# A change to a kernel

A Trainium2 kernel in Tile. Each change is traced through the code before it is run; then its result is given, and at the end why.

## The inputs

From the reference program:

~~~python
D_MODEL = 2048
BATCH = 1
SEQ = 256
DEPTH = 1
HEAD_DIM = 128
MIX_WIDTH = D_MODEL
FOURIER_WIDTH = MIX_WIDTH // 4
ATTN_WIDTH = MIX_WIDTH - FOURIER_WIDTH
N_Q_HEADS = ATTN_WIDTH // HEAD_DIM
GQA_GROUP = 3
N_KV_HEADS = N_Q_HEADS // GQA_GROUP
KV_WIDTH = N_KV_HEADS * HEAD_DIM
FOURIER_GROUP_DIM = 128
N_FOURIER_GROUPS = FOURIER_WIDTH // FOURIER_GROUP_DIM
IN_WIDTH = ATTN_WIDTH + 2 * KV_WIDTH + FOURIER_WIDTH
WINDOW = 128
BLOCK = 128
D_FF = ((8 * D_MODEL // 3 + 127) // 128) * 128
CONV_WIDTH = 3
EPS = 1e-6
NEG_INF = -1e30
kernel_name = "hybrid_window_gqa_fnet_convffn_block"
_drawn_inputs = setup_inputs
def setup_inputs(seed: int = 0) -> dict:
    key = jax.random.key(seed)
    ks = jax.random.split(key, 16)
    f32 = jnp.float32
    x = jax.random.normal(ks[0], (BATCH, SEQ, D_MODEL), f32)
    norm1_g = 1.0 + 0.02 * jax.random.normal(ks[1], (D_MODEL,), f32)
    w_in = jax.random.normal(ks[2], (D_MODEL, IN_WIDTH), f32) * D_MODEL ** -0.5
    sink = 0.5 * jax.random.normal(ks[3], (N_Q_HEADS,), f32)
    w_fourier = jax.random.normal(ks[4], (N_FOURIER_GROUPS, FOURIER_GROUP_DIM, FOURIER_GROUP_DIM), f32) * FOURIER_GROUP_DIM ** -0.5
    attn_out_g = 1.0 + 0.02 * jax.random.normal(ks[5], (ATTN_WIDTH,), f32)
    fourier_out_g = 1.0 + 0.02 * jax.random.normal(ks[6], (FOURIER_WIDTH,), f32)
    w_out = jax.random.normal(ks[7], (MIX_WIDTH, D_MODEL), f32) * MIX_WIDTH ** -0.5
    norm2_g = 1.0 + 0.02 * jax.random.normal(ks[8], (D_MODEL,), f32)
    w_up = jax.random.normal(ks[9], (D_MODEL, 2 * D_FF), f32) * D_MODEL ** -0.5
    dw_w = jax.random.normal(ks[10], (CONV_WIDTH, 1, D_FF), f32) * CONV_WIDTH ** -0.5
    dw_b = 0.02 * jax.random.normal(ks[11], (D_FF,), f32)
    w_down = jax.random.normal(ks[12], (D_FF, D_MODEL), f32) * D_FF ** -0.5
    normf_g = 1.0 + 0.02 * jax.random.normal(ks[13], (D_MODEL,), f32)
    return {"x": x, "norm1_g": norm1_g, "w_in": w_in, "sink": sink, "w_fourier": w_fourier,
            "attn_out_g": attn_out_g, "fourier_out_g": fourier_out_g, "w_out": w_out,
            "norm2_g": norm2_g, "w_up": w_up, "dw_w": dw_w, "dw_b": dw_b, "w_down": w_down,
            "normf_g": normf_g}
def setup_inputs(seed=0):
    import zlib
    import numpy as np
    out = dict(_drawn_inputs(seed))
    spreads = {}
    factors = {'attn_out_g': 4.24,
     'fourier_out_g': 7.13,
     'norm2_g': 4.707,
     'dw_b': 6.794,
     'normf_g': 2.775}
    for name, (base, spread) in spreads.items():
        noise = np.random.default_rng([zlib.crc32(name.encode()), seed]).standard_normal(out[name].shape)
        drawn = base * np.exp(spread * noise) if base else spread * noise
        out[name] = __import__('jax').numpy.asarray(drawn.astype(out[name].dtype))
    for name, factor in factors.items():
        out[name] = (out[name] * factor).astype(out[name].dtype)
    return out
~~~

## The kernel

This version passes the check below. Parts that the changes do not touch are left out, as marked.

~~~python
from contextlib import ExitStack
import concourse.bass as bass
import concourse.tile as tile
from concourse import mybir
from concourse._compat import with_exitstack
from concourse.masks import make_identity
F32 = mybir.dt.float32
F32R = mybir.dt.float32r
AF = mybir.ActivationFunctionType
ALU = mybir.AluOpType
P = 128
D = 2048
S = 256
NK = D // P
HD = 128
NH = 12
NKV = 4
GQA = 3
NG = 4
AW = NH * HD
FW = NG * P
DFF = 5504
NF = DFF // P
EPS = 1e-6
WINDOW = 128
FAR = 1e32
WARM = 10
V_G1, V_G2, V_GA, V_GF, V_DW, V_DB, V_SINK = 0, 16, 32, 44, 48, 177, 220
V_N = 232
def slopes():
    def pow2(n):
        start = 2.0 ** (-8.0 / n)
        return [start ** (i + 1) for i in range(n)]
    return pow2(8) + pow2(16)[0::2][: NH - 8]
QK_ORDER = []
for _g in range(NKV):
    QK_ORDER += [("k", _g)] + [("q", _g * GQA + _i) for _i in range(GQA)]
OPENING = {("q", 1): 4, ("q", 7): 4, ("q", 10): 4}
OPENING.update({("k", g): 4 for g in range(NKV)})
N_U, N_V, N_QK = 0, 4, 8
N_OUT = N_QK + len(QK_ORDER)
OUT_ORDER = [(0, 0), (1, 0), (0, 1), (1, 1), (0, 3), (0, 2), (1, 3), (1, 2)]
OUT_ORDER += [(c, k) for c in (2, 3) for k in range(4)]
GROUPS = [list(range(4))] + [list(range(k, k + 8)) for k in range(4, 36, 8)]
LATE = list(range(36, 40))
LAST = list(range(40, NF))
SETS = [(0, 2)] + [(g, c) for g in range(1, len(GROUPS)) for c in range(2)]
FIRST_SET, LAST_SET = {0: SETS[0], 1: SETS[0]}, {0: SETS[-2], 1: SETS[-1]}
PRODUCTS = {
# ... lines 50 to 53 left out
PATTERNS = ["uuu" + "su" + "suu" * 6] + ["uuu" + "su" * 13 + "s"] * 3
PATTERNS += ["uuu" + "su" * 11 + "lslslsl"]
def ff_items():
    def ups(tiles):
        return [(kind, j) for j in tiles for kind in ("gate", "val")]
    def products(g):
        return [("product", *s, p) for s in SETS if s[0] == g for p in PRODUCTS[s[1]]]
    items = ups(GROUPS[0])
    for g, pattern in enumerate(PATTERNS):
        end = g == len(GROUPS) - 1
        todo = {
            "u": ups(LATE + LAST if end else GROUPS[g + 1]),
            "s": products(g),
            "l": [("down", 0, c) for c in range(4)] if end else [],
        }
        items += [todo[c].pop(0) for c in pattern]
        assert not any(todo.values())
    return items + [("last", c) for c in range(4)]
@with_exitstack
# ... lines 73 to 81 left out
    w_up: bass.AP,
    w_down: bass.AP,
    w_down_late: bass.AP,
    w_down_last: bass.AP,
    normf_g: bass.AP,
    c_pos: bass.AP,
    c_chan: bass.AP,
    c_rel: bass.AP,
    out: bass.AP,
):
    nc = tc.nc
    SL = slopes()
    ctx.enter_context(tc.manual_schedule())
    base = ctx.enter_context(tc.tile_pool(name="base", bufs=1))
    wp = ctx.enter_context(tc.tile_pool(name="wp", bufs=1))
    dram = ctx.enter_context(tc.tile_pool(name="dram", bufs=1, space=bass.MemoryType.DRAM))
    mm = ctx.enter_context(tc.tile_pool(name="mm", bufs=4, space=bass.MemoryType.PSUM))
    dn = ctx.enter_context(tc.tile_pool(name="dn", bufs=4, space=bass.MemoryType.PSUM))
    def f32(ap):
        return ap.bitcast(F32)
    def in_turn(ap):
        return ap.rearrange("p (a e) -> p e a", a=2)
    def by_parity(ap):
        return ap.rearrange("p (e a) -> p a e", a=2)
    def from_halves(t, q):
        return t.rearrange("p (a q e) -> p q e a", a=2, q=2)[:, q]
    def bank(pool, name):
        return pool.tile([P, 512], F32, tag=pool.name, name=name)
    units = [(None, 2048, "first")] * N_V
    units += [(w_in[i - N_V], 2048, "first" if i < N_QK else "still") for i in range(N_V, 24)]
    units += [(w_out[i], 2048, "moving") for i in range(16)]
    n_front = len(units)
    items, up_index = ff_items(), {}
    FIRST_PRODUCT = min(n for n, it in enumerate(items) if it[0] == "product")
    for n, it in enumerate(items):
        if it[0] == "product":
            continue
        up_index[n] = len(units)
        if it[0] in ("gate", "val"):
            form = "still" if n < FIRST_PRODUCT else "thirds"
            units.append((w_up[2 * it[1] + (it[0] == "val")], 2048, form))
        elif it[0] == "down":
            units.append((w_down_late[4 * it[1] + it[2]], 2048, "product"))
        else:
            units.append((w_down_last[it[1]], 512 * len(LAST), "product"))
    RAW = 3
    raws, halves = {}, {}
    PLACES = {"still": (0, 16), "thirds": (0, 32), "first": (16, 16), "moving": (0, 0), "product": (28, 28)}
    def parts_tile(name, place):
        t = wp.tile([P, 2 * 2048 + 128], F32R, tag="parts", name=name, bufs=3)
        oh, ol = PLACES[place]
        return t[:, oh : oh + 2048], t[:, 2048 + ol : 4096 + ol]
    def load(i):
        if i < len(units) - 1 and i not in raws:
            src, n, _ = units[i]
            raws[i] = wp.tile([P, 2048], F32, tag="raw", name=f"raw{i}", bufs=RAW)
            nc.sync.dma_start(raws[i][:, 0:n], src)
    def split(i):
        if i >= len(units):
            return
        _, n, place = units[i]
        raw = raws[i][:, 0:n]
        hi, lo = (t[:, 0:n] for t in parts_tile(f"parts{i}", place))
        nc.scalar.activation(hi, raw, AF.Copy)
        nc.vector.tensor_tensor(lo, raw, f32(hi), ALU.subtract)
        halves[i] = hi, lo
        load(i + RAW)
        load_more(i + RAW)
    KS = S + 512
    front = ctx.enter_context(ExitStack())
    fr = front.enter_context(tc.tile_pool(name="front", bufs=1))
    u_raw = fr.tile([P, NK + NK * KS], F32, tag="u_raw", name="u_raw")
    g1 = u_raw[:, 0:NK]
    def load_u(k, n):
        s = slice(NK + k * KS if k else 0, NK + (k + n) * KS)
        nc.sync.dma_start(u_raw[:, s], u_in[:, s])
    U_LOADS = [1] * 6 + [2] * 5
    for n, size in enumerate(U_LOADS):
        load_u(sum(U_LOADS[:n]), size)
    vec = base.tile([P, V_N], F32, tag="vec", name="vec")
    xs = [base.tile([P, 2, 512], F32, tag=f"xs{c}", name=f"xs{c}") for c in range(4)]
    for i in range(RAW):
        load(N_V + i)
        for c in (0, 1) if i == 0 else (2, 3) if i == 1 else ():
            nc.sync.dma_start(xs[c], x[:, :, c * 512 : (c + 1) * 512])
    warm = base.tile([P, 2], F32, tag="warm", name="warm")
    nc.vector.memset(warm, 0.0)
    nc.scalar.activation(warm[:, 0:1], warm[:, 1:2], AF.Copy)
    ones = base.tile([P, P], F32, tag="ones", name="ones")
    nc.gpsimd.memset(ones, 1.0)
    half_pow = base.tile([P, 2], F32, tag="half_pow", name="half_pow")
    nc.gpsimd.memset(half_pow, -0.5)
    ident = base.tile([P, P], F32, tag="ident", name="ident")
    make_identity(nc, ident)
    ps = bank(dn, "ps_warm")
    for _ in range(WARM):
        nc.tensor.matmul(ps[:, 0:P], ones, ones, start=True, stop=True)
    def split_scaled(dst, src, g):
        hi, lo = dst
        nc.scalar.activation(hi, src, AF.Copy, scale=g)
        nc.vector.scalar_tensor_tensor(lo, src, g, f32(hi), ALU.mult, ALU.subtract)
    def hi_lo(t):
        return (t[:, q * S : (q + 1) * S].rearrange("p (a e) -> p a e", a=2) for q in range(2))
    def lo_by_half(t):
        t = t.rearrange("p (a q e) -> p q a e", a=2, q=2)
        return t[:, 0], t[:, 1]
    hT = []
    for c in range(4):
        t = base.tile([P, 4, 512], F32R, tag=f"hT{c}", name=f"hT{c}")
        hT.append(t)
    def hk(k):
        return hT[k // 4][:, k % 4, :]
    def block(t, part, b, halves):
        o = b * S + part * P if halves else part * S + b * P
        return t[:, o : o + P]
    ps_u = [bank(mm, f"ps_u{b}") for b in range(2)]
    def u_weights(k, n):
        if k % 4 == 0:
            halves[k // 4] = parts_tile(f"parts{k // 4}", "first")
        q = k % 4
        hi, lo = (t[:, 512 * q : 512 * (q + n)] for t in halves[k // 4])
        hi, lo = (t.rearrange("p (k f) -> p k f", f=512) for t in (hi, lo))
        raw = u_raw[:, NK + k * KS : NK + (k + n) * KS]
        raw = raw.rearrange("p (k f) -> p k f", f=KS)[:, :, S:KS]
# ... lines 206 to 211 left out
    def u_tokens(k):
        o = NK + k * KS
        raw = u_raw[:, o : o + S].rearrange("p (a e) -> p a e", a=2)
        split_scaled(lo_by_half(hk(k)), raw, g1[:, k : k + 1])
    def u_products(k):
        hi, lo = (t[:, k % 4 * 512 : (k % 4 + 1) * 512] for t in halves[k // 4])
        for n, (part, w) in enumerate([(0, hi), (1, hi), (0, lo)]):
            for b in range(2):
                nc.tensor.matmul(
                    ps_u[b], block(hk(k), part, b, True), in_turn(w),
                    start=k == 0 and n == 0, stop=k == NK - 1 and n == 2,
                )
    k = 0
    for size in U_LOADS:
        if k:
            u_tokens(k)
# ... lines 228 to 237 left out
    cat_pool = pa.enter_context(tc.tile_pool(name="cat", bufs=16))
    ph = pa.enter_context(tc.tile_pool(name="pa", bufs=1))
    chan = cat_pool.tile([P, 512], F32, tag="cat", name="chan")[:, 0 : 2 * P]
    wfs = cat_pool.tile([P, FW], F32, tag="cat", name="wfs")
    pos = cat_pool.tile([P, 512], F32, tag="cat", name="pos")
    Gs = [cat_pool.tile([P, FW], F32, tag="cat", name=f"G{c}") for c in range(2)]
    pos_hi = cat_pool.tile([P, 512], F32R, tag="cat", name="pos_hi")
    pos_lo = cat_pool.tile([P, 512], F32R, tag="cat", name="pos_lo")
    rel = cat_pool.tile([P, 512], F32, tag="cat", name="rel")
    chan_hl, wfs_hi, wfs_lo = (
        cat_pool.tile([P, 512], F32R, tag="cat", name=n) for n in ("chan_hl", "wfs_hi", "wfs_lo")
# ... lines 249 to 252 left out
    def load_more(i):
        if i == N_V + RAW:
            nc.sync.dma_start(vec[:, NK:V_N], vecs[:, NK:V_N])
            nc.sync.dma_start(rel, c_rel)
    def vcol(o, n=1):
        return vec[:, o : o + n]
    def rstd_of(ssq, width, name, n=2, r=None):
        var = base.tile([P, n], F32, tag="var" + name, name="var" + name)
        nc.vector.tensor_scalar(var, ssq, 1.0 / width, EPS, ALU.mult, ALU.add)
        if r is None:
            r = base.tile([P, n], F32, tag="rstd" + name, name="rstd" + name)
        nc.gpsimd.tensor_tensor(r, var, half_pow[:, 0:n], ALU.pow)
        return r
    def row_ssq(parts, t, c, b, name):
        junk = wp.tile([P, 512], F32, tag="junk", name=f"junk{name}{c}{b}")
        nc.scalar.activation(
            junk, t[:, b, :], AF.Square, accum_out=parts[:, b, c : c + 1]
        )
    def spread_diagonals(r, name):
        dgs = []
        for b in range(2):
            dg = base.tile([P, P], F32, tag=f"diag{b}", name=f"diag{name}{b}")
            nc.vector.tensor_scalar(dg, ident, r[:, b : b + 1], None, ALU.mult)
            dgs.append(dg)
        return dgs
    def spread_sums(dgs, name):
        ps = bank(dn, "ps_spread" + name)
        for b in range(2):
            nc.tensor.matmul(
                ps[:, b * P : (b + 1) * P], ones, dgs[b], start=True, stop=True
            )
        return ps
    def spread(r, dst, name):
        ps = spread_sums(spread_diagonals(r, name), name)[:, :S]
        nc.vector.tensor_copy(by_parity(dst), ps.rearrange("p (a e) -> p a e", a=2))
    def moving_weights(hi, lo, n, kk, act, b, ps, first, last, q0=0, halves=False):
        for q, k in enumerate(kk, q0):
            ah, al = (block(act(k), part, b, halves) for part in range(2))
            wh, wl = (in_turn(w[:, q * n : (q + 1) * n]) for w in (hi, lo))
            nc.tensor.matmul(ps, ah, wh, start=first and q == q0, stop=False)
            nc.tensor.matmul(ps, al, wh, start=False, stop=False)
            nc.tensor.matmul(
                ps, ah, wl, start=False, stop=last and q == q0 + len(kk) - 1
            )
    def still_weights(hi, lo, ps, kk, lag=0):
        todo = [("hi", k) for k in kk[: lag + 1]]
        for n, k in enumerate(kk):
            todo.append(("lo", k))
            todo += [("hi", q) for q in kk[lag + 1 + n : lag + 2 + n]]
        for part, k in todo:
            h = hT[k // 4][:, k % 4, :]
            s = slice(k * P, (k + 1) * P)
            if part == "hi":
                nc.tensor.matmul(ps, hi[:, s], in_turn(h), start=k == 0, stop=False)
            else:
                nc.tensor.matmul(
                    ps[:, 0:S], lo[:, s], in_turn(h)[:, 0:P], start=False, stop=k == NK - 1
                )
    def still_thirds(hi, lo, ps):
        for k in range(NK):
            h = hT[k // 4][:, k % 4, :]
            s = slice(k * P, (k + 1) * P)
            for n, (w, part) in enumerate([(hi, 0), (hi, 1), (lo, 0)]):
                nc.tensor.matmul(
                    ps[:, 0:S], w[:, s], in_turn(h)[:, part * P : (part + 1) * P],
                    start=k == 0 and n == 0, stop=k == NK - 1 and n == 2,
                )
    later = []
    def step(i, ahead=2):
        todo, later[:] = list(later), []
        for g in todo:
            next(g, None)
        split(i + ahead)
        for g in todo:
            for _ in g:
                pass
    before, beside, behind = {}, {}, {}
    def at(when, i, f, *a):
        when.setdefault(i, []).append((f, a))
    def run(when, i):
        for f, a in when.pop(i, []):
            f(*a)
    def unit(i, work):
        run(before, i)
        work(*halves.pop(i))
        run(beside, i)
        step(i)
        run(behind, i)
    split(4)
    split(5)
    ssq1 = base.tile([P, 2, 4], F32, tag="ssq1", name="ssq1")
    r1 = base.tile([P, 2], F32, tag="rstd1", name="rstd1")
    rq_neg = ph.tile([P, 2], F32, tag="rq_neg", name="rq_neg")
    rq_pos = ph.tile([P, 2], F32, tag="rq_pos", name="rq_pos")
    rq_inv = ph.tile([P, 2], F32, tag="rq_inv", name="rq_inv")
    sink_neg = ph.tile([P, NH], F32, tag="sink_neg", name="sink_neg")
    def token_sums(c):
        for b in range(2):
            row_ssq(ssq1, xs[c], c, b, "a")
    def token_scales():
        tot1 = base.tile([P, 2], F32, tag="tot1", name="tot1")
        nc.vector.tensor_reduce(tot1, ssq1, mybir.AxisListType.X, ALU.add)
        rstd_of(tot1, D, "1", r=r1)
    def query_scales():
        nc.vector.tensor_scalar(rq_neg, r1, -(HD**-0.5), None, ALU.mult)
        nc.vector.tensor_scalar(rq_pos, r1, HD**-0.5, None, ALU.mult)
        nc.vector.reciprocal(rq_inv, rq_pos)
    def rows_out(hi, lo, ps):
        for b in range(2):
            r = r1[:, b : b + 1]
            nc.scalar.activation(hi[:, b, :], ps[b], AF.Copy, scale=r)
            nc.vector.scalar_tensor_tensor(
                lo[:, b, :], ps[b], r, f32(hi[:, b, :]), ALU.mult, ALU.subtract
            )
    def row_parts(name):
        return [
            ph.tile([P, 2, FW], F32R, tag=f"{name}_{p}", name=f"{name}_{p}")
            for p in ("hi", "lo")
        ]
    u_hi, u_lo = row_parts("u")
    v_hi, v_lo = row_parts("v")
    r1b = ph.tile([P, S], F32, tag="r1b", name="r1b")
    for c in range(4):
        at(beside if c < 2 else behind, 4, token_sums, c)
    at(behind, 4, token_scales)
    at(beside, 5, rows_out, u_hi, u_lo, ps_u)
    at(behind, 5, query_scales)
    def key_scales():
        row = dram.tile([1, S], F32, tag="row", name="row1")
        nc.gpsimd.dma_start(row[0].rearrange("(p b) -> p b", p=P), r1)
        nc.gpsimd.dma_start(r1b, row[0].partition_broadcast(P))
    at(behind, 5, key_scales)
    cat = {}
    def feature_out(ps, slot, g, sq, first):
        t = cat_pool.tile([P, 512], F32R, tag="cat", name=f"cat{slot}")
        split_scaled(hi_lo(t), ps, g)
        cat[slot] = t
        one = sq if first else ph.tile([P, S], F32, tag="sq1", name=f"sq{slot}", bufs=1)
        nc.scalar.activation(one.rearrange("p (a e) -> p a e", a=2), ps, AF.Square)
        if not first:
            nc.gpsimd.tensor_tensor(sq, sq, one, ALU.add)
    sums, r_af = {}, {}
    def total(sq, part):
        ps = bank(dn, "ps_tot" + part)
        for b in range(2):
            nc.tensor.matmul(
                ps[:, b : b + 1], sq[:, b * P : (b + 1) * P], ones[:, 0:1],
                start=True, stop=True,
            )
        sums[part] = ps
    def total_scale(part, width):
        r_af[part] = rstd_of(sums.pop(part)[:, 0:2], width, part)
    held = {}
    def fourier_parts():
        for t, lo in ((chan_hl[:, 0 : 2 * P], chan_hl[:, 2 * P :]), (wfs_hi, wfs_lo)):
            src = chan if lo is not wfs_lo else wfs
            nc.scalar.activation(t, src, AF.Copy)
            nc.vector.tensor_tensor(lo, src, f32(t), ALU.subtract)
    def fourier_positions():
        nc.scalar.activation(pos_hi, pos, AF.Copy)
        nc.vector.tensor_tensor(pos_lo, pos, f32(pos_hi), ALU.subtract)
    def fourier_weights():
        for part in range(2):
            ps = held["g", part] = bank(dn, f"ps_g{part}")
            for n, (o, w) in enumerate([(0, wfs_hi), (2 * P, wfs_hi), (0, wfs_lo)]):
                a = chan_hl[:, o + part * P : o + (part + 1) * P]
                nc.tensor.matmul(ps, a, in_turn(w), start=n == 0, stop=n == 2)
    def fourier_weights_out():
        for part in range(2):
            nc.scalar.activation(Gs[part], held.pop(("g", part)), AF.Copy)
    H = S // 2
    us = []
    def fourier_rows():
        for g in range(NG):
            ps = held["f", g] = bank(dn, f"ps_f{g}")
            for b in range(2):
                for n, (u, w) in enumerate(
                    [(u_hi, pos_hi), (u_hi, pos_lo), (u_lo, pos_hi)]
                ):
                    nc.tensor.matmul(
                        ps[:, 0:S], u[:, b, g * P : (g + 1) * P], from_halves(w, b),
                        start=b == 0 and n == 0, stop=b == 1 and n == 2,
                    )
    def fourier_rows_out():
        for g in range(NG):
            t = ph.tile([P, 512], F32, tag="sc", name=f"uf{g}", bufs=4)[:, 0:S]
            if g % 2:
                nc.scalar.activation(t, held.pop(("f", g))[:, 0:S], AF.Copy)
            else:
                nc.vector.tensor_copy(t, held.pop(("f", g))[:, 0:S])
            us.append(t)
    sq_f = ph.tile([P, S], F32, tag="sqf", name="sq_f")
    def fourier_channels(g):
        ps = held["y", g] = bank(dn, f"ps_y{g}")
        for part, o, n in ((0, 0, H + 1), (1, H + 1, H - 1)):
            nc.tensor.matmul(
                ps[:, o : o + n], Gs[part][:, g * P : (g + 1) * P],
                us[g][:, o : o + n], start=True, stop=True,
            )
    def fourier_channels_copy(g):
        h = held["h", g] = ph.tile([P, S], F32, tag="tmp", name=f"yh{g}", bufs=2)
        nc.scalar.activation(h, held.pop(("y", g))[:, 0:S], AF.Copy)
    def fourier_channels_join(g):
        h = held.pop(("h", g))
        y = held["y", g] = ph.tile([P, S], F32, tag="add", name=f"y{g}", bufs=2)
        nc.vector.tensor_tensor(y[:, 1:H], h[:, 1:H], h[:, H + 1 : S], ALU.add)
        nc.vector.tensor_tensor(
            y[:, H + 1 : S], h[:, H - 1 : 0 : -1], h[:, S - 1 : H : -1], ALU.subtract
        )
        nc.vector.tensor_copy(y[:, 0 : H + 1 : H], h[:, 0 : H + 1 : H])
    def fourier_channels_out(g):
        y = by_parity(held.pop(("y", g)))
        feature_out(y, NH + g, vcol(V_GF + g), sq_f, g == 0)
    def distances():
        for b in range(2):
            s = slice(b * S, (b + 1) * S)
            nc.vector.tensor_scalar(rel[:, s], rel[:, s], rq_inv[:, b : b + 1], None, ALU.mult)
        nc.vector.tensor_scalar(sink_neg, vcol(V_SINK, NH), -1.0, None, ALU.mult)
    at(beside, 6, fourier_parts)
    at(beside, 5, fourier_positions)
    at(before, 8, fourier_weights)
    at(beside, 8, fourier_weights_out)
    at(before, 7, fourier_rows)
    at(beside, 7, fourier_rows_out)
    at(beside, 8, lambda: rows_out(v_hi, v_lo, ps_v))
    at(behind, 8, distances)
    def fourier_channels_steps():
        for g in range(NG):
            i = 9 + g
            at(beside, i, fourier_channels_copy, g)
            at(beside, i + 1, fourier_channels_join, g)
            at(behind, i + 1, fourier_channels_out, g)
        at(beside, 15, total_scale, "f", FW)
    ps_v = [bank(mm, f"ps_v{b}") for b in range(2)]
    for c in range(4):
        def work(hi, lo):
            for b in range(2):
                moving_weights(
                    hi, lo, 512, range(4 * c, 4 * c + 4), hk, b, ps_v[b], c == 0, c == 3,
                    halves=True,
                )
        unit(N_V + c, work)
    qk_sb, st = {}, {}
    sq_a = ph.tile([P, S], F32, tag="sq", name="sq_a")
    def qk_out(kind, h, ps):
        tmp = ph.tile([P, S], F32, tag="tmp", name=f"tmp_{kind}{h}", bufs=2)
        nc.scalar.activation(tmp, ps[:, S : 2 * S], AF.Copy)
        add = ph.tile([P, S], F32, tag="add", name=f"add_{kind}{h}", bufs=2)
        nc.vector.tensor_tensor(add, ps[:, 0:S], tmp, ALU.add)
        if kind == "k":
            nc.vector.tensor_tensor(add, add, r1b, ALU.mult)
        st["add", kind, h] = add
    def qk_parts(kind, h):
        add = st.pop(("add", kind, h))
        t = ph.tile([P, 512], F32R, tag=f"{kind}T", name=f"{kind}T{h}", bufs=2)
        if kind == "k":
            hi, lo = (
                t.rearrange("p (a q b r) -> p q a b r", a=2, q=2, b=2)[:, q] for q in range(2)
# ... lines 511 to 514 left out
        else:
            split_scaled(hi_lo(t), by_parity(add), -1.0 / float(SL[h]))
        qk_sb[kind, h] = t
    def scores(h):
        ps = st["s", h] = bank(dn, f"ps_s{h}")
        qT, kT = qk_sb.pop(("q", h)), qk_sb["k", h // GQA]
        for b in range(2):
            for n, (qo, part) in enumerate([(0, 0), (0, 1), (S, 0)]):
                nc.tensor.matmul(
                    ps[:, b * S : (b + 1) * S],
                    qT[:, qo + b * P : qo + (b + 1) * P],
                    from_halves(kT, part),
                    start=n == 0,
                    stop=n == 2,
                )
    def scores_out(h):
        ps = st.pop(("s", h))
        sc = ph.tile([P, 512], F32, tag="sc", name=f"sc{h}", bufs=4)
        mx = ph.tile([P, 2], F32, tag="mx", name=f"mx{h}", bufs=2)
        neg = ph.tile([P, 2], F32, tag="neg", name=f"neg{h}", bufs=2)
# ... lines 535 to 541 left out
        nc.vector.tensor_scalar(neg, neg, sink_neg[:, h : h + 1], None, ALU.min)
        st["sc", h] = sc, neg
    def exps(h):
        sc, neg = st["sc", h]
        sm = ph.tile([P, 2], F32, tag="sm", name=f"sm{h}", bufs=2)
        ex = ph.tile([P, 2], F32, tag="ex", name=f"ex{h}", bufs=2)
        for b in range(2):
            s = slice(b * S, (b + 1) * S)
            nc.scalar.activation(
                sc[:, s], sc[:, s], AF.Exp, scale=rq_pos[:, b : b + 1],
                bias=neg[:, b : b + 1], accum_out=sm[:, b : b + 1],
            )
        nc.scalar.activation(ex, neg, AF.Exp, bias=vcol(V_SINK + h))
        st["sc", h] = sc, sm, ex
    def weigh(h):
        sc, sm, ex = st["sc", h]
        nc.vector.tensor_tensor(sm, sm, ex, ALU.add)
        nc.vector.reciprocal(ex, sm)
        for b in range(2):
            s = slice(b * S, (b + 1) * S)
            nc.vector.tensor_scalar(sc[:, s], sc[:, s], ex[:, b : b + 1], None, ALU.mult)
    def turn(h):
        ps = st["t", h] = bank(dn, f"ps_t{h}")
        sc = st.pop(("sc", h))[0]
        for sb in range(2):
            for b in range(2):
                nc.tensor.transpose(
                    ps[:, b * S + sb * P : b * S + (sb + 1) * P],
                    sc[:, b * S + sb * P : b * S + (sb + 1) * P],
                    ident,
                )
    def turn_out(h):
        ps = st.pop(("t", h))
        pt = [
            ph.tile([P, 512], F32R, tag=f"pt{q}", name=f"pt{q}{h}", bufs=2)
            for q in range(2)
        ]
        nc.scalar.activation(pt[0], ps, AF.Copy)
        nc.vector.tensor_tensor(pt[1], ps, f32(pt[0]), ALU.subtract)
        st["p", h] = pt
    def values(h):
        g = h // GQA
        pt = st.pop(("p", h))
        ps = st["o", h] = bank(dn, f"ps_o{h}")
        for sb in range(2):
            for n, (v, q) in enumerate([(v_hi, 0), (v_hi, 1), (v_lo, 0)]):
                nc.tensor.matmul(
                    ps[:, 0:S],
                    v[:, sb, g * HD : (g + 1) * HD],
                    from_halves(pt[q], sb),
                    start=sb == 0 and n == 0,
                    stop=sb == 1 and n == 2,
                )
    def values_out(h):
        ps = by_parity(st.pop(("o", h))[:, 0:S])
        feature_out(ps, h, vcol(V_GA + h), sq_a, h == 0)
    slot_of = {kh: N_QK + n for n, kh in enumerate(QK_ORDER)}
    for i in range(N_QK, N_OUT + 8):
        heads = {i - s: h for (kind, h), s in slot_of.items() if kind == "q"}
        new = [kh for kh, s in slot_of.items() if i - s == 1]
        if i - 9 in range(NG):
            at(before, i, fourier_channels, i - 9)
        if 5 in heads:
            at(before, i, values, heads[5])
        if 4 in heads:
            at(before, i, turn, heads[4])
        if i == 15:
            at(before, i, total, sq_f, "f")
        if 2 in heads:
            at(before, i, scores, heads[2])
        if 3 in heads:
            at(beside, i, weigh, heads[3])
        for kind, h in new:
            at(beside, i, lambda k=kind, h=h: qk_out(k, h, st.pop(("ps", k, h))))
        if 4 in heads:
            at(beside, i, turn_out, heads[4])
        for kind, h in new:
            at(beside, i, qk_parts, kind, h)
        if 5 in heads:
            at(beside, i, values_out, heads[5])
        if 2 in heads:
            at(beside, i, scores_out, heads[2])
            at(behind, i, exps, heads[2])
    fourier_channels_steps()
    for n, (kind, h) in enumerate(QK_ORDER):
        def work(hi, lo):
            ps = st["ps", kind, h] = bank(mm, f"ps_{kind}{h}")
            still_weights(hi, lo, ps, range(NK), lag=OPENING.get((kind, h), 0))
        unit(N_QK + n, work)
    hT2 = []
    ssq2 = base.tile([P, 2, 4], F32, tag="ssq2", name="ssq2")
    added = set()
    def out_add(c, part, ps):
        for b in range(2):
            xb = xs[c][:, b, :]
            nc.vector.scalar_tensor_tensor(
                xb, ps[b], r_af[part][:, b : b + 1], xb, ALU.mult, ALU.add
            )
    def out_sums(c):
        for b in range(2):
            row_ssq(ssq2, xs[c], c, b, "b")
    def out_post(c, part, ps):
        out_add(c, part, ps)
        yield
        out_sums(c)
    def turn_x(c):
        turn_x_out(c, turn_x_in(c))
    def turn_x_in(c):
        pss = []
        for q2 in range(2):
            ps = bank(dn, f"ps_x{c}{q2}")
            for q in range(2):
                for b in range(2):
                    k4 = 2 * q2 + q
                    nc.tensor.transpose(
                        ps[:, q * S + b * P : q * S + (b + 1) * P],
                        xs[c][:, b, k4 * P : (k4 + 1) * P],
# ... lines 659 to 662 left out
    def turn_x_out(c, pss):
        t = base.tile([P, 4, 512], F32R, tag=f"hT{c}", name=f"hU{c}")
        for k4 in range(4):
            ps = pss[k4 // 2][:, k4 % 2 * S : (k4 % 2 + 1) * S]
            ps = ps.rearrange("p (a e) -> p a e", a=2)
            split_scaled(lo_by_half(t[:, k4, :]), ps, vcol(V_G2 + 4 * c + k4))
        hT2.append(t)
    at(before, N_OUT + 6, total, sq_a, "a")
    at(beside, N_OUT + 6, total_scale, "a", AW)
    ps_a = {}
    for n, (c, kq) in enumerate(OUT_ORDER):
        i = N_OUT + n
        def work(hi, lo):
            if kq == 0:
                ps_a[c] = [bank(mm, f"ps_a{c}{b}") for b in range(2)]
            if kq == 3:
                ps_a[c, "f"] = [bank(dn, f"ps_ff{c}{b}") for b in range(2)]
            ps = ps_a[c] if kq < 3 else ps_a[c, "f"]
            for b in range(2):
                moving_weights(
                    hi, lo, 512, range(4 * kq, 4 * kq + 4), cat.get, b, ps[b],
                    kq in (0, 3), kq in (2, 3),
                )
        unit(i, work)
        if kq >= 2:
# ... lines 688 to 691 left out
            if n == len(OUT_ORDER) - 1:
                later.append(out_post(c, part, ps))
                continue
            at(behind if (c, kq) == (0, 2) else beside, i + 1, out_add, c, part, ps)
            if last:
                at(behind, i + 1, out_sums, c)
                at(before, i + 2, lambda c=c: st.update({("x", c): turn_x_in(c)}))
                at(beside, i + 2, lambda c=c: turn_x_out(c, st.pop(("x", c))))
    pa.close()
    assert not (before or beside or behind), (before, beside, behind)
    fp = ctx.enter_context(tc.tile_pool(name="fp", bufs=2))
    hT[:] = hT2
    r2b = fp.tile([P, S], F32, tag="r2b", name="r2b", bufs=1)
    parts = {}
    gate_out, sums_of, act = {}, {}, {}
    def scaled_sum(ps, name, whole):
        add = fp.tile([P, S], F32, tag="fadd", name=f"fa_{name}", bufs=3)
# ... lines 709 to 716 left out
        tmp = fp.tile([P, 512], F32, tag="ftmp", name=f"ft_{name}", bufs=1)[:, 0:S]
# ... lines 718 to 721 left out
    def add_scaled(xb, u, b):
        nc.vector.scalar_tensor_tensor(xb, u, r2[:, b : b + 1], xb, ALU.mult, ALU.add)
    def gate_conv(j):
        ga = sums_of.pop(f"g{j}")
        w = [vcol(V_DW + 3 * j + i) for i in range(3)]
        cv = fp.tile([P, S], F32, tag="cv", name=f"cv{j}")
        nc.scalar.activation(cv, ga, AF.Identity, bias=vcol(V_DB + j), scale=w[1])
        nc.vector.scalar_tensor_tensor(
            cv[:, 1:S], ga[:, 0 : S - 1], w[0], cv[:, 1:S], ALU.mult, ALU.add
        )
        nc.vector.scalar_tensor_tensor(
            cv[:, 0 : S - 1], ga[:, 1:S], w[2], cv[:, 0 : S - 1], ALU.mult, ALU.add
        )
        gate_out[j] = cv
    def gate_gelu(j):
        cv = gate_out[j]
        nc.scalar.activation(cv, cv, AF.Gelu)
    def val_mult(j):
        va, ge = sums_of.pop(f"v{j}"), gate_out.pop(j)
        if j >= LATE[0]:
            if j == LAST[-1]:
                act[j] = fp.tile([P, 512], F32R, tag="ftmp", name=f"act_{j}", bufs=1)
            elif j % 2 == 0:
                pair = fp.tile([P, 2, 512], F32R, tag="va", name=f"act_{j}", bufs=3)
# ... lines 746 to 751 left out
        if q == 0:
            parts[g, k] = fp.tile([P, 4, S], F32, tag="va", name=f"va{g}k{k}", bufs=3)
        o = parts[g, k][:, q, :].rearrange("p (a e) -> p a e", a=2)
        nc.vector.tensor_tensor(o, by_parity(va), by_parity(ge), ALU.mult)
    def act_parts(j):
        (hi, lo), va = hi_lo(act[j]), by_parity(sums_of.pop(j))
        nc.scalar.activation(hi, va, AF.Copy)
        nc.vector.tensor_tensor(lo, va, f32(hi), ALU.subtract)
    PLACE = {"P1": (0, 0), "P2": (1, 0), "N4": (1, 1)}
    PLACE.update({"N5": (1, 1), "P6": (0, 0), "P7": (0, 1), "N3": (1, 0)})
    def block_of(g, name):
        k, t = PLACE[name]
        return parts[g, k][:, 0 : len(GROUPS[g]) // 2, t * P : (t + 1) * P]
    def operand(g, name):
        o = fp.tile([P, 2, 4, P], F32R, tag=f"op_{name}", name=f"op_{name}", bufs=1)
        o = o[:, :, 0 : len(GROUPS[g]) // 2]
        a = block_of(g, name)
        nc.scalar.activation(o[:, 0], a, AF.Copy)
        nc.vector.tensor_tensor(o[:, 1], a, f32(o[:, 0]), ALU.subtract)
        parts[name] = o
    def operand_sums(g, half):
        a00, a10, a01, a11 = (block_of(g, n) for n in ("P1", "P7", "P2", "N4"))
        tt = nc.vector.tensor_tensor
        if half == 0:
            tt(a11, a10, a11, ALU.subtract)
            tt(a10, a00, a10, ALU.subtract)
        else:
            tt(a00, a11, a00, ALU.subtract)
            tt(a01, a00, a01, ALU.add)
    ring, ring_tiles = [(g, c, w) for g, c in SETS for w in "abdc"], {}
    ring_next = [0]
    def weights_of(g, c, w):
        return w_down[SETS.index((g, c)) * 4 + "abcd".index(w)]
    def ring_load():
        if ring_next[0] < len(ring):
            key = ring[ring_next[0]]
            ring_next[0] += 1
            ring_tiles[key] = fp.tile([P, 2048], F32, tag="rawd", name="rawd%d%d%s" % key)
            nc.sync.dma_start(ring_tiles[key], weights_of(*key))
    pending = []
    def split_product(g, c, p):
        raw = {w: ring_tiles.get((g, c, w)) for w in "abcd"}
# ... lines 794 to 806 left out
        elif p == "N4":
            pending.append(lambda: first_sums(*SETS[SETS.index((g, c)) + 1]))
    def load_last():
        i = len(units) - 1
        raws[i] = fp.tile([P, 2048], F32, tag="sumw", name=f"raw{i}", bufs=1)
        nc.sync.dma_start(raws[i][:, 0 : units[i][1]], units[i][0])
    def first_sums(g, c):
        a, b = ring_tiles[g, c, "a"], ring_tiles[g, c, "b"]
        x = ring_tiles["x"] = fp.tile([P, 2048], F32, tag="sumw", name=f"sumw{g}{c}", bufs=1)
        nc.vector.tensor_tensor(x, a, b, ALU.add)
        nc.gpsimd.dma_start(b, weights_of(g, c, "d"), accum_op=ALU.add)
    def split_item(n):
        if n >= len(items):
            return
        it = items[n]
        if n in up_index:
            split(up_index[n])
            if pending:
                pending.pop(0)()
        else:
            while pending:
                pending.pop(0)()
            split_product(*it[1:])
    def ff_step(n):
        todo, later[:] = list(later), []
        for f in todo:
            next(f, None)
        run(beside, n)
        split_item(n + 2)
        for f in todo:
            for _ in f:
                pass
        run(behind, n)
    def up_posts(n, kind, j, ps):
        if kind == "gate":
            at(beside, n + 1, scaled_sum, ps, f"g{j}", n >= FIRST_PRODUCT)
            at(beside, n + 2, gate_conv, j)
            at(behind, n + 2, gate_gelu, j)
        else:
            at(beside, n + 1, scaled_sum, ps, f"v{j}", n >= FIRST_PRODUCT)
            at(beside, n + 2, val_mult, j)
            ends = [n for n, tiles in enumerate(GROUPS) if j == tiles[-1]]
            if ends:
                g = ends[0]
                at(behind, n + 1, operand, g, "P1")
                at(behind, n + 2, operand, g, "N4")
                at(behind, n + 3, operand_sums, g, 0)
                at(behind, n + 4, operand, g, "P7")
                at(behind, n + 4, operand, g, "P2")
                at(behind, n + 5, operand_sums, g, 1)
                at(behind, n + 5, operand, g, "N5")
                at(behind, n + 6, operand, g, "N3")
                at(behind, n + 7, operand, g, "P6")
            if j >= LATE[0]:
                at(behind, n + 2, act_parts, j)
    held = {(c, p): bank(dn, f"ps_{p}_{c}") for c in range(2) for p in ("P1", "N5")}
    Z = {
        (c, p): fp.tile([P, 512], F32, tag=f"z_{p}{c}", name=f"z_{p}{c}", bufs=1)
        for c in range(2)
        for p in ("P6", "P7")
    }
    def product_out(g, c, p, ps):
        tt = nc.vector.tensor_tensor
        if p in ("P6", "P7"):
            z = Z[c, p]
            if g == 0:
                nc.scalar.activation(z, ps, AF.Copy)
            else:
                tt(z, ps, z, ALU.add)
        else:
            n, t = {"P2": (0, 0), "N3": (1, 0), "N4": (0, 1)}[p]
            add_scaled(xs[2 * n + c][:, t, :], ps, t)
    def shared_out(c):
        p1, n5, u, p7 = held[c, "P1"], held[c, "N5"], Z[c, "P6"], Z[c, "P7"]
        x00, x10, x01, x11 = (xs[2 * n + c][:, t, :] for n in range(2) for t in range(2))
        w = wp.tile([P, 512], F32, tag="junk", name=f"sum01_{c}")
# ... lines 883 to 892 left out
        add_scaled(x11, w, 1)
    def by_parts(ps, o, hi, lo, first, last, tiles, step, at):
        for p in range(tiles):
            s = slice(p * step + at, p * step + at + 512)
            wh, wl = in_turn(hi[:, s]), in_turn(lo[:, s])
            end = last and p == tiles - 1
            nc.tensor.matmul(ps, o[:, 0, p, :], wh, start=first and p == 0, stop=False)
            nc.tensor.matmul(ps, o[:, 1, p, :], wh, start=False, stop=False)
            nc.tensor.matmul(ps, o[:, 0, p, :], wl, start=False, stop=end)
    def down_out(c, pss):
        for b in range(2):
            add_scaled(xs[c][:, b, :], pss[b], b)
    ssq3 = base.tile([P, 2, 5], F32, tag="ssq3", name="ssq3")
    def square_sum(c, b, part, o, n):
        junk = wp.tile([P, 512], F32, tag="junk", name=f"junkc{c}{b}{part}")
        nc.scalar.activation(
            junk[:, 0:n], xs[c][:, b, o : o + n], AF.Square,
            accum_out=ssq3[:, b, part : part + 1],
        )
    def gain(c, b):
        xb = xs[c][:, b, :]
        nc.gpsimd.tensor_tensor(xb, xb, gfb[:, c * 512 : (c + 1) * 512], ALU.mult)
    def last_post(c, b, ps, o=0, n=512, part=None):
        add_scaled(xs[c][:, b, o : o + n], ps, b)
        square_sum(c, b, c if part is None else part, o, n)
    def most_of(b, n):
        tot = base.tile([P, 1], F32, tag=f"tot3{b}", name=f"tot3{b}")
        nc.vector.tensor_reduce(tot, ssq3[:, b, 0:n], mybir.AxisListType.X, ALU.add)
        var = base.tile([P, 1], F32, tag=f"part3{b}", name=f"part3{b}")
        nc.vector.tensor_scalar(var, tot, 1.0 / D, EPS, ALU.mult, ALU.add)
        return var
    def last_scale(b, n, var):
        v = base.tile([P, 1], F32, tag=f"var3{b}", name=f"var3{b}")
        nc.vector.scalar_tensor_tensor(
            v, ssq3[:, b, n : n + 1], 1.0 / D, var, ALU.mult, ALU.add
        )
        r = base.tile([P, 1], F32, tag=f"rstd3{b}", name=f"rstd3{b}")
        nc.gpsimd.tensor_tensor(r, v, half_pow[:, 0:1], ALU.pow)
        return r
# ... lines 932 to 942 left out
            nc.sync.dma_start(rows[:, c * 512 : (c + 1) * 512], y)
            yield
    pair = []
    for q in range(2):
        kind, j = items[q]
        ps = bank(mm, f"ps_{kind}{j}")
        pair.append((ps, *halves.pop(n_front + q)))
        still_weights(*pair[q][1:], ps, range(12))
        if q == 0:
            ff_step(0)
            turn_x(3)
            hT[:] = hT2
    for ps, hi, lo in pair:
        still_weights(hi, lo, ps, range(12, NK))
    tot2 = base.tile([P, 2], F32, tag="tot2", name="tot2")
    nc.vector.tensor_reduce(tot2, ssq2, mybir.AxisListType.X, ALU.add)
    r2 = rstd_of(tot2, D, "2")
    spread(r2, r2b, "2")
    ff_step(1)
    up_posts(1, *items[0], pair[0][0])
    up_posts(2, *items[1], pair[1][0])
    for n, it in enumerate(items):
        if n < 2:
            continue
        if it[0] == "last":
            break
        if n in (FIRST_PRODUCT - 9, FIRST_PRODUCT - 8):
            ring_load()
        if n == FIRST_PRODUCT - 6:
            pending.append(lambda: first_sums(*SETS[0]))
        if it[0] in ("gate", "val"):
            kind, j = it
            ps = bank(mm, f"ps_{kind}{j}")
            if n < FIRST_PRODUCT:
                still_weights(*halves.pop(up_index[n]), ps, range(NK), lag=4 if n == 2 else 0)
            else:
                still_thirds(*halves.pop(up_index[n]), ps)
            ff_step(n)
            up_posts(n, kind, j, ps)
            continue
        if it[0] == "product":
            kind, g, c, p = it
            hi, lo = halves.pop(it)
            both = c == 2
            shape = (2, 1024) if both else (4, 512)
            for cc in (0, 1) if both else (c,):
                o = 512 * cc if both else 0
                if (cc, p) in held:
                    first, end = (g, c) == FIRST_SET[cc], (g, c) == LAST_SET[cc]
                    by_parts(held[cc, p], parts[p], hi, lo, first, end, *shape, o)
                    continue
                ps = bank(mm, f"ps_{p}{g}{cc}")
                by_parts(ps, parts[p], hi, lo, True, True, *shape, o)
                at(beside, n + 1, product_out, g, cc, p, ps)
            if (g, c) == LAST_SET.get(c) and p == "P6":
                todo = shared_out(c)
                for m in (1, 3, 5):
                    at(behind, n + m, next, todo, None)
        else:
            kind, g, c = it
            hi, lo = halves.pop(up_index[n])
            ps = [bank(mm, f"ps_l{g}{c}{b}") for b in range(2)]
            for b in range(2):
                moving_weights(hi, lo, 512, LATE, act.get, b, ps[b], True, True)
            at(beside, n + 1, down_out, c, ps)
            if (g, c) == (0, 0):
                gfb = base.tile([P, D], F32, tag="hT0", name="gfb")
# ... lines 1010 to 1012 left out
    def split_last(c):
        raw, n = raws[i + c], 512 * len(LAST)
        o = PLACES["product"][0]
        hi, lo = halves[i + c] = [
            fp.tile([P, 2048], F32R, tag="rawd", name=f"{h}{i + c}")[:, o : o + n]
            for h in ("hi", "lo")
        ]
        nc.scalar.activation(hi[:, 0:n], raw[:, 0:n], AF.Copy)
        nc.vector.tensor_tensor(lo[:, 0:n], raw[:, 0:n], f32(hi[:, 0:n]), ALU.subtract)
    def last_product(c, b, o=0, n=512, part=None):
        hi, lo = halves[i + c]
        ps = bank(dn, f"ps_e{c}{b}{o}")[:, 0:n]
        for q, k in enumerate(LAST):
            wh, wl = (
# ... lines 1027 to 1056 left out
def _layout(inp):
    import numpy as np
    f = lambda a: np.ascontiguousarray(np.asarray(a), dtype=np.float32)
    x = f(inp["x"]).reshape(P, 2, D)
    by_parity = np.arange(S).reshape(P, 2).T.reshape(-1)
    def in_turn(w):
        return f(w).reshape(*w.shape[:-1], -1, 256, 2).swapaxes(-1, -2).reshape(w.shape)
    def tiles(v):
        return f(v).reshape(-1, P).T
    def moving(w, cols):
        return in_turn(w[:, cols]).reshape(-1, 4, P, cols.stop - cols.start).transpose(
            0, 2, 1, 3
        ).reshape(-1, P, 4 * (cols.stop - cols.start))
    def still(w, c0):
        return f(w[:, c0 : c0 + P]).reshape(-1, P, P).transpose(1, 0, 2).reshape(1, P, -1)
    w_in = np.asarray(inp["w_in"])
    start = {"q": 0, "k": AW}
    kv = NKV * HD
    win = np.concatenate(
        [moving(w_in, slice(AW + kv, AW + 2 * kv))]
        + [still(w_in, start[t] + h * HD) for t, h in QK_ORDER]
    )
    u0 = AW + 2 * kv
# ... lines 1080 to 1088 left out
    wup = np.concatenate(
        [still(w_up, o + j * P) for j in range(NF) for o in (0, DFF)]
    )
    w_dn = np.asarray(inp["w_down"])
    def rows_by(tiles, cols, width=512):
        w = in_turn(w_dn[tiles[0] * P : (tiles[-1] + 1) * P, cols : cols + width])
        return w.reshape(len(tiles), P, width).transpose(1, 0, 2).reshape(P, -1)
    downs = []
    for g, c in SETS:
        half = len(GROUPS[g]) // 2
        width = 1024 if c == 2 else 512
        for k in (GROUPS[g][0], GROUPS[g][half]):
            for n in (0, 1024):
                downs.append(rows_by(range(k, k + half), n + (0 if c == 2 else 512 * c), width))
    late = [rows_by(LATE, 512 * c) for c in range(4)]
    dw = f(inp["dw_w"]).reshape(3, NF, P).transpose(2, 1, 0).reshape(P, 3 * NF)
    sink = np.broadcast_to(f(inp["sink"])[None, :], (P, NH))
# ... lines 1106 to 1137 left out
def kernel(**inputs):
# ... lines 1139 to 1142 left out
    for name, a in _layout(inputs).items():
        arrays[f"in_{name}"] = a
        args.append(nc.dram_tensor(f"in_{name}", a.shape, F32, kind="ExternalInput").ap())
    args.append(nc.dram_tensor("out_y", (S, D), F32, kind="ExternalOutput").ap())
# ... lines 1147 to 1151 left out
~~~

## The check

Each version is built for the chip and then run in the instruction-level simulator with its race detector on. The run must end, and the outputs must be finite and agree with the reference within bounds. A version can fail by a data race, a semaphore race, a deadlock, NaN or inf, wrong values, a read of memory that it has not written, or a refusal by the build. The simulator fills memory that was never written with NaN and refuses most reads of bytes that still belong to an earlier tile. Tile gives a tile its slot at its first write; tiles of one tag take their slots in the order in which the code first writes them, while other ready work may be reordered; a deadlock over slots is found when the kernel is built.

## Change 1, to the kernel above

~~~diff
--- before.py
+++ after.py
@@ -112,13 +112,15 @@
     units += [(w_out[i], 2048, "moving") for i in range(16)]
     n_front = len(units)
     items, up_index = ff_items(), {}
+    def in_thirds(j):
+        return j >= LATE[0]
     FIRST_PRODUCT = min(n for n, it in enumerate(items) if it[0] == "product")
     for n, it in enumerate(items):
         if it[0] == "product":
             continue
         up_index[n] = len(units)
         if it[0] in ("gate", "val"):
-            form = "still" if n < FIRST_PRODUCT else "thirds"
+            form = "thirds" if in_thirds(it[1]) else "still"
             units.append((w_up[2 * it[1] + (it[0] == "val")], 2048, form))
         elif it[0] == "down":
             units.append((w_down_late[4 * it[1] + it[2]], 2048, "product"))
@@ -155,7 +157,7 @@
     def load_u(k, n):
         s = slice(NK + k * KS if k else 0, NK + (k + n) * KS)
         nc.sync.dma_start(u_raw[:, s], u_in[:, s])
-    U_LOADS = [1] * 6 + [2] * 5
+    U_LOADS = [1] * 8 + [2] * 4
     for n, size in enumerate(U_LOADS):
         load_u(sum(U_LOADS[:n]), size)
     vec = base.tile([P, V_N], F32, tag="vec", name="vec")
@@ -384,11 +386,11 @@
     at(behind, 5, key_scales)
     cat = {}
     def feature_out(ps, slot, g, sq, first):
+        one = sq if first else ph.tile([P, S], F32, tag="sq1", name=f"sq{slot}", bufs=1)
+        nc.scalar.activation(one.rearrange("p (a e) -> p a e", a=2), ps, AF.Square)
         t = cat_pool.tile([P, 512], F32R, tag="cat", name=f"cat{slot}")
         split_scaled(hi_lo(t), ps, g)
         cat[slot] = t
-        one = sq if first else ph.tile([P, S], F32, tag="sq1", name=f"sq{slot}", bufs=1)
-        nc.scalar.activation(one.rearrange("p (a e) -> p a e", a=2), ps, AF.Square)
         if not first:
             nc.gpsimd.tensor_tensor(sq, sq, one, ALU.add)
     sums, r_af = {}, {}
@@ -579,10 +581,10 @@
         nc.scalar.activation(pt[0], ps, AF.Copy)
         nc.vector.tensor_tensor(pt[1], ps, f32(pt[0]), ALU.subtract)
         st["p", h] = pt
-    def values(h):
+    def values(h, pool):
         g = h // GQA
         pt = st.pop(("p", h))
-        ps = st["o", h] = bank(dn, f"ps_o{h}")
+        ps = st["o", h] = bank(pool, f"ps_o{h}")
         for sb in range(2):
             for n, (v, q) in enumerate([(v_hi, 0), (v_hi, 1), (v_lo, 0)]):
                 nc.tensor.matmul(
@@ -602,26 +604,29 @@
         if i - 9 in range(NG):
             at(before, i, fourier_channels, i - 9)
         if 5 in heads:
-            at(before, i, values, heads[5])
+            at(before, i, values, heads[5], mm if i < N_OUT else dn)
         if 4 in heads:
             at(before, i, turn, heads[4])
         if i == 15:
             at(before, i, total, sq_f, "f")
         if 2 in heads:
             at(before, i, scores, heads[2])
+        for kind, h in new:
+            if kind == "q":
+                at(beside, i, lambda k=kind, h=h: qk_out(k, h, st.pop(("ps", k, h))))
+        if 4 in heads:
+            at(beside, i, turn_out, heads[4])
         if 3 in heads:
             at(beside, i, weigh, heads[3])
         for kind, h in new:
-            at(beside, i, lambda k=kind, h=h: qk_out(k, h, st.pop(("ps", k, h))))
-        if 4 in heads:
-            at(beside, i, turn_out, heads[4])
-        for kind, h in new:
+            if kind == "k":
+                at(beside, i, lambda k=kind, h=h: qk_out(k, h, st.pop(("ps", k, h))))
             at(beside, i, qk_parts, kind, h)
-        if 5 in heads:
-            at(beside, i, values_out, heads[5])
         if 2 in heads:
             at(beside, i, scores_out, heads[2])
             at(behind, i, exps, heads[2])
+        if 5 in heads:
+            at(beside, i, values_out, heads[5])
     fourier_channels_steps()
     for n, (kind, h) in enumerate(QK_ORDER):
         def work(hi, lo):
@@ -839,11 +844,11 @@
         run(behind, n)
     def up_posts(n, kind, j, ps):
         if kind == "gate":
-            at(beside, n + 1, scaled_sum, ps, f"g{j}", n >= FIRST_PRODUCT)
+            at(beside, n + 1, scaled_sum, ps, f"g{j}", in_thirds(j))
             at(beside, n + 2, gate_conv, j)
             at(behind, n + 2, gate_gelu, j)
         else:
-            at(beside, n + 1, scaled_sum, ps, f"v{j}", n >= FIRST_PRODUCT)
+            at(beside, n + 1, scaled_sum, ps, f"v{j}", in_thirds(j))
             at(beside, n + 2, val_mult, j)
             ends = [n for n, tiles in enumerate(GROUPS) if j == tiles[-1]]
             if ends:
@@ -973,7 +978,7 @@
         if it[0] in ("gate", "val"):
             kind, j = it
             ps = bank(mm, f"ps_{kind}{j}")
-            if n < FIRST_PRODUCT:
+            if not in_thirds(j):
                 still_weights(*halves.pop(up_index[n]), ps, range(NK), lag=4 if n == 2 else 0)
             else:
                 still_thirds(*halves.pop(up_index[n]), ps)
~~~

### Trace

1. The diff, in order.
   - `in_thirds(j)` is new, true for `j >= LATE[0]` = 36. `form` in `units` follows it, which affects the offsets inside tag "parts".
   - `U_LOADS` goes from `[1]*6+[2]*5` to `[1]*8+[2]*4`: the `u_raw` DMAs and the first products.
   - `feature_out`: the Square into `one` (tag "sq1", or `sq`) now precedes the "cat" tile and its split.
   - `values(h, pool)`: `ps_o` comes from `mm` for i < N_OUT = 24, else from `dn`.
   - The `beside` order becomes q `qk_out`, `turn_out`, `weigh`, k `qk_out`, `qk_parts`, `scores_out`, `values_out`.
   - `up_posts` and the item loop choose `scaled_sum`'s flag and the matmul form by `in_thirds(j)`, not by `n`.

2. Form and flag. GROUPS[0] gives 8 items and PATTERNS[0] opens with "uuu", so FIRST_PRODUCT = 11. Items 0..10 were "still". Now every gate/val with j = 0..35 is "still", and j = 36..42 is "thirds". Do placement, matmuls and post agree for each j?
   - j=5, after the first product: `form` "still", places (0, 16); `still_weights` runs; the flag is False.
   - j=36: "thirds", places (0, 32); `still_thirds`; the flag is True.
   - All three use the same predicate on the same j. The pair written by hand, items 0 and 1, has j=0: still form, flag False.
   - "thirds" ends at 2048+32+2048 = 4128 of 4176 or more columns (the tile has 4224), so it fits.

3. Does the bank hold what a False flag reads? `still_weights` with lag 0 issues hi0, lo0, hi1, ..., hi15, lo15. hi0 has start=True over 512 columns. By the Trainium skill's page on PSUM it clears the whole bank's bits, and the rest accumulate. Columns 0:256 get hi·h_hi + lo·h_hi and 256:512 get hi·h_lo. `still_thirds` adds the same three products into 0:S. The sum is the same mathematically. The branches of `scaled_sum` are partly left out, but the False branch served items 0..10 and depends on the bank's shape, which is now given for j ≤ 35.

4. Tag "ftmp", bufs=1: `scaled_sum` allocates `tmp` from it, and `act_42` shares it. Could a longer run of the False branch meet `act_42` while it is live? The last False item is val 35. GROUPS[-1] is 28..35, so that item is issued in PATTERNS[3]. `act_42` is allocated in `val_mult(42)`, near the end of PATTERNS[4]. Items 36..42 between them carry True. Each earlier `tmp` is a short temporary of one call. Whether `split_product` uses "ftmp" is left out; its printed neighbours use "sumw" and "rawd". No cycle appears.

5. Is `hT` still intact for the longer use of `in_turn(h)`? `gfb` takes tag "hT0" at the ("down", 0, 0) item. The pattern "uuu"+"su"*11+"lslslsl" holds 14 u = 2·7, all before the first l. So every gate/val matmul is issued earlier, and the slot is given after its release.

6. `U_LOADS`: 8+8 = 16 = NK. Starts are k = 0,1,...,7,8,10,12,14. `load_u(0,1)` covers 0..NK+KS; `load_u(7,1)` covers NK+7·KS..NK+8·KS; `load_u(14,2)` ends at NK+16·KS, the tile's end. Does any pair straddle a four-block parts tile? Pairs begin at k%4 = 0 or 2, so `512 * (q + n)` reaches at most 2048. A new parts tile is made at k%4==0, and k = 0,4,8,12 are all visited. The loop's body is partly left out; the new starts are the old ones plus 7, handled as size 1 like 1..5.

7. `feature_out`. For first=True, `one` is `sq_a` or `sq_f`, written whole by the Square before any later `sq, sq, one` add. Otherwise "sq1" (bufs=1) is written by ScalarE after the previous GpSimd add has released it, and that add was issued one call earlier. It waits on nothing in its own call. The Square and the split only read `ps`, so swapping them changes no value. Operands are unchanged: ScalarE reads PSUM or SBUF and writes fp32 SBUF, and GpSimd touches SBUF only.

8. Cat ring: 11 setup tiles plus 16 cat tiles over 16 slots. The last allocation, for head 11, comes in `values_out` at i = 23+5 = 28. `rel` is last used by `scores_out(11)` at i = 25. At any shared i, `values_out` now follows `scores_out`, so an allocation comes later relative to reads of `rel`. The setup tiles are done by i = 12 (`Gs` in `fourier_channels(3)`). Closed.

9. `mm` banks: could `ps_o` make four slots too few, or a cycle? The q slots are 9-11, 13-15, 17-19, 21-23, so values run at i = 14,15,16,18,19,20,22,23 in `mm` and 24 is the first i outside.
   - i=14: `ps_o0` is written in `before`, with ps of slot 13 live until `beside` 14. Then ps of slot 14 is allocated. Three are live.
   - i=15: `ps_o1` is written. o0 was released by `values_out` in `beside` 14 and slot 13's bank by `qk_out` in `beside` 14. Live: slot 14, o1, then slot 15.
   - If the slots come free in the order of their first writes, then where `values` runs at i-1, i and i+1, o(i+1) takes the slot of o(i-1), read in `beside` i-1, and qk(i+1) takes that of qk(i-1), read in `beside` i. Both reads are issued before the PE write.

10. The hand-over to the out phase. i=23: o of slot 18's head and the bank of slot 23. i=24: `ps_a0` takes two; slot 23's bank is live until `qk_out` in `beside` 24, so three are live. i=25: `ps_a1` takes two, making four, with slot 23's bank already read. Values of heads from i=24 on (24, 26, 27, 28) use `dn`, so `mm` is not asked for a fifth. In `dn`, i=28 holds `ps_o` plus two `ps_ff`, three of four, as in the old order.

11. `dn` in the middle: i=12 has `y` of g=3, and scores of slot 10's head; i=15 has turn, total and scores. Removing `ps_o` before 24 only frees banks. All are read in `beside` of the same i, except `sums["f"]`, which `total_scale` reads in `beside` 15 as well.

12. The new `beside` order, by producer.
   - `new` has at most one entry. A q runs `qk_out`, which sets `st["add", ...]`, before `qk_parts` pops it. A k runs `qk_out` directly before `qk_parts`. The lambda's defaults bind kind and h.
   - `weigh` needs `exps` from `behind` i-1, and `turn` comes in `before` i+1. `turn_out` needs `turn` in `before` i.
   - "pt0"/"pt1" have bufs=2: `values` pops the older head in `before` i, then `turn_out` writes. "sc" has 4: sc of slot 9's head at i=11 follows uf0's release at i=9.
   - "tmp" and "add": the fourier steps are registered after the loop, so they still run last in `beside`. Join g comes before copy g+1, and `qk_out`'s pair is finished before them.
   - No name is popped before it is set.

13. A PSUM bank conflict from `ps_o` beside another engine's read in `mm`? Each `ps_o` is its own whole bank (`[P, 512]` fp32 = 2 KiB), so a ScalarE or VectorE read of slot i-1's bank meets a different bank. Reuse waits on the release.

14. Weighing. The riskiest new access is the first matmul of `ps_o` and of `ps_a` in the four-slot `mm` ring. It is closed by `mm if i < N_OUT else dn` together with `qk_out` and `values_out` in `beside`. The form change is consistent by one predicate. What remains is the unseen parts of `scaled_sum`, the opening loop and `split_product`. No fault was found, so the forecast is a pass.

Verdict before the run: it passes the check (chance of passing: 90 in 100).

### Result

The version passed the check. It also gave the right result on a Trainium2 chip.

## Why change 1 passed

A near version deadlocked:

~~~text
DeadlockException: Deadlock detected!
Tile ps_o9_1870 (needed by I-1871, InstMatmult from kernel.py::590) is waiting for a slot of tag 'mm' of pool 'mm' (bufs=4); all of that tag's slots are held by ps_a00_1747, ps_a01_1748, ps_a10_1819, ps_a11_1820.
Tile raw31_1923 (needed by I-1924, InstDMACopy from kernel.py::140) is waiting for a slot of tag 'raw' of pool 'wp' (bufs=3); all of that tag's slots are held by raw28_1725, raw29_1800, raw30_1863.
If the tiles on a line above must be live at the same time, raise bufs= for their tag or give some of them another tag.
  line 1152, in kernel: with tile.TileContext(nc) as tc:
~~~

From that version to this one:

~~~diff
--- before.py
+++ after.py
@@ -582,8 +582,8 @@
         nc.vector.tensor_tensor(pt[1], ps, f32(pt[0]), ALU.subtract)
         st["p", h] = pt
-    def values(h):
+    def values(h, pool):
         g = h // GQA
         pt = st.pop(("p", h))
-        ps = st["o", h] = bank(mm, f"ps_o{h}")
+        ps = st["o", h] = bank(pool, f"ps_o{h}")
         for sb in range(2):
             for n, (v, q) in enumerate([(v_hi, 0), (v_hi, 1), (v_lo, 0)]):
@@ -605,5 +605,5 @@
             at(before, i, fourier_channels, i - 9)
         if 5 in heads:
-            at(before, i, values, heads[5])
+            at(before, i, values, heads[5], mm if i < N_OUT else dn)
         if 4 in heads:
             at(before, i, turn, heads[4])
~~~

The risky move is `ps_o` into the four-slot `mm` ring, where the output products also take banks. `ps_a[c]` takes two `mm` banks at i=24 (c=0) and two at i=25 (c=1). `OUT_ORDER` finishes c=0 only with (0, 2) at i=29, and `out_add` reads it behind i=30. From i=26 to then all four are held.

Head 9 has slot 21, so `values` runs before unit 26. The near version took `bank(mm, f"ps_o{h}")` there. Its message shows this: `ps_o9_1870` waits for an `mm` slot held by `ps_a00`, `ps_a01`, `ps_a10`, `ps_a11`. Their release needs output products issued after `ps_o9`. `raw31` also waits, likely because the split that frees `raw28` comes after `values_out` for head 9.

`mm if i < N_OUT else dn` sends the values at i = 24, 26, 27 and 28 to `dn`. From i=14, where the first `ps_o` comes, to i=23 the demand on `mm` peaks at three: one `ps_o` and two query or key banks. In `dn`, i=28 holds one `ps_o` and two `ps_ff`. The deciding rule comes from the message and the code: a tile waits until a slot of its tag is free, and here the releasing work stands later in the order.

The trace in hindsight. The forecast was right. Step 10 decided it: two banks at i=24, two at i=25, and later values in `dn`; step 9's count of three before that also holds. The trace did not say how long the four stay held, which is until behind i=30.

Step 2 is false in "j=5, after the first product": gate 5 is item 10, before FIRST_PRODUCT = 11, and only val 5, item 12, follows it. The predicate still agrees for both.

Steps 3, 4 and 6 rested partly on left-out lines of `scaled_sum`, `split_product` and the opening loop. The pass, in the simulator and on the chip, settles those doubts for this version.

To carry over. When a short-lived PSUM tile moves to another pool, count that pool's live banks at every step, including the phase hand-over, and find the first release of the long-held banks. If all of that pool's banks are held there and the release needs work that depends on the new tile or that, as under this kernel's `manual_schedule`, is held behind it on its engine, the build deadlocks: give the tile another pool or tag there, as here, raise `bufs=` where banks allow, or issue the releasing work earlier.
